# A change to a kernel

A Trainium2 kernel in raw Bass. Each change is traced through the code before it is run; then its result is given, and at the end why.

## The inputs

From the reference program:

~~~python
D_MODEL = 2048
BATCH = 1
SEQ = 256
DEPTH = 1
GRID_W = 64
CTX_LEN = 256
N_MIXERS = 2
S5_GROUP = 16
S5_GROUPS = D_MODEL // S5_GROUP
S5_STATE = 64
S5_DT_MIN = 0.001
S5_DT_MAX = 0.1
HG_HEADS = 16
HG_DK = D_MODEL // HG_HEADS
HG_DV = D_MODEL // HG_HEADS
HG_CHUNK = 32
MLP_HIDDEN = 4 * D_MODEL
NORM_EPS = 1e-6
DEPTH_2 = 2
CONV_DIM = D_MODEL // 2
CONV_GROUPS = 8
CONV_GROUP_DIM = CONV_DIM // CONV_GROUPS
CONV_WIDTH = 31
CONV_PAD = (CONV_WIDTH - 1) // 2
SGU_DIM = D_MODEL // 2
SGU_HEADS = 8
SGU_HEAD_DIM = SGU_DIM // SGU_HEADS
CHUNK = 128
IN_DIM = 2 * CONV_DIM + 2 * SGU_DIM
MIX_DIM = CONV_DIM + SGU_DIM
FNET_GROUPS = 8
FNET_GROUP_DIM = D_MODEL // FNET_GROUPS
D_FF = ((8 * D_MODEL + 3 * 256 - 1) // (3 * 256)) * 256
N_EVEN = (DEPTH_2 + 1) // 2
N_ODD = DEPTH_2 // 2
RMS_EPS = 1e-6
LN_EPS = 1e-5
_first_inputs = second_inputs
_narrow_inputs = second_inputs
_drawn_inputs = setup_inputs
def setup_inputs(seed=0):
    out = dict(first_inputs(seed))
    for name, value in second_inputs(seed + 1).items():
        if name != "x":
            out[name + "_2"] = value
    return out
def setup_inputs(seed=0):
    import zlib
    import numpy as np
    out = dict(_drawn_inputs(seed))
    spreads = {}
    factors = {}
    for name, (base, spread) in spreads.items():
        noise = np.random.default_rng([zlib.crc32(name.encode()), seed]).standard_normal(out[name].shape)
        drawn = base * np.exp(spread * noise) if base else spread * noise
        out[name] = __import__('jax').numpy.asarray(drawn.astype(out[name].dtype))
    for name, factor in factors.items():
        out[name] = (out[name] * factor).astype(out[name].dtype)
    return out
~~~

## The kernel

This version passes the check below. Parts that the changes do not touch are left out, as marked.

~~~python
from contextlib import ExitStack
import numpy as np
import concourse.bass as bass
from concourse import mybir
F32 = mybir.dt.float32
F32R = mybir.dt.float32r
I32 = mybir.dt.int32
ALU = mybir.AluOpType
ACT = mybir.ActivationFunctionType
AX = mybir.AxisListType
P = 128
D = 2048
KT = D // P
TOK = 256
L = 8
NCH = TOK // L
GRP, NST = 16, 64
GT = P // GRP
CB = GT
NCB = KT * CB
POW = L + 1
UK, UN = 4, 512
SLOTS = 4
NT = UN // P
EPS = 1e-6
LN_EPS = 1e-5
ds = bass.ds
# ... lines 28 to 50 left out
class Chain:
    def __init__(self, eng, sem, base=0):
        self.eng, self.sem, self.n, self.base = eng, sem, 0, base
    def __call__(self, ins):
        self.n += 1
        return ins.then_inc(self.sem, 1)
    def settle(self):
        self.eng.wait_ge(self.sem, self.base + self.n)
def two_layer_kernel(nc, a, out):
    ctx = ExitStack()
    with ctx:
# ... lines 62 to 77 left out
        xin = whole("xin", [P, KT, 2 * TOK], F32R)
        consts = whole("consts", [P, 2 * P + 1])
        ident, ones, quad = consts[:, 0:P], consts[:, P:2 * P], consts[:, 2 * P:2 * P + 1]
        par = whole("par", [P, 4 * P])
        ada = whole("ada", [P, 4 * KT])
# ... lines 83 to 96 left out
        xc = s5("xc", [64, L, P])
# ... lines 98 to 100 left out
        bpow = s5("bpow", [P, 2, CB, P])
        cpow_at = s5.at
        cpow = [s5(f"cpow{i}", [P, 2, CB, POW * GRP]) for i in range(2)]
        craw_at = s5.at
        craw = s5("craw", [P, 2, 2, NST])
# ... lines 106 to 120 left out
        zt = s5("zt", [NCH, L, P])
# ... lines 122 to 173 left out
        ps = [acc[:, i, :] for i in range(8)]
# ... lines 175 to 177 left out
        xch = [ctx2.rearrange("(c j) d -> c j d", j=L), x2.rearrange("(c j) d -> c j d", j=L)]
        w_mod = a["w_mod"][0].rearrange("(k p) n -> p k n", p=P)
        c_view = [a["s5_c_re"][0].rearrange("d (k g) h p -> k (g h) d p", g=GT),
# ... lines 181 to 222 left out
        x_tile, c_tile = sem("x_tile"), sem("c_tile")
        xt_scaled, xt_done = sem("xt_scaled"), sem("xt_done")
        u_tr, u_sb = sem("u_tr"), sem("u_sb")
        v_done, s_done, y_done = sem("v_done"), sem("s_done"), sem("y_done")
        y_gelu, zt_tr, zt_sb, z_tr, z_hi, z_lo = (sem(n) for n in ("y_gelu", "zt_tr", "zt_sb", "z_tr", "z_hi", "z_lo"))
        c_sel, c_sb, cpow_done = sem("c_sel"), sem("c_sb"), sem("cpow_done")
        k_done, r_sb, r_out, t_in = sem("k_done"), sem("r_sb"), sem("r_out"), sem("t_in")
        bpow_done, e_tr, e_sb, bd_sb = sem("bpow_done"), sem("e_tr"), sem("e_sb"), sem("bd_sb")
        ada_sb, ada_col, ada_done = sem("ada_sb"), sem("ada_col"), sem("ada_done")
        dve_step, pool_step = sem("dve_step"), sem("pool_step")
# ... lines 233 to 287 left out
        def GEMM_SP(sp):
            def unit(u, slot, src, k, col, early=None):
# ... lines 290 to 293 left out
                sp.dma_start(raw[:, slot, :, :], src[:, ds(k * UK, UK), ds(col, UN)]).then_inc(raw_ready[slot], 16)
# ... lines 295 to 299 left out
            sp.wait_ge(z_lo, KT)
            sp.wait_ge(ada_done, KT)
# ... lines 302 to 309 left out
            with sp.Fori(0, MLP_PARTS) as q:
                with sp.Fori(0, 4) as i:
                    block_(32 * q + (4 * i + MLP[0]), w_in, q * (4 * UN) + i * UN)
                with sp.Fori(0, 4) as i:
                    block_(32 * q + (4 * i + (MLP[0] + 16)), w_out, i * UN, q * 4)
            with sp.Fori(0, 8) as i:
                block_(4 * i + AB_IN[0], w_ab_in, i * UN)
# ... lines 317 to 319 left out
            with sp.Fori(0, 4) as i:
                block_(4 * i + AB_OUT[0], w_ab_out, i * UN)
            def ffn(l, base):
                with sp.Fori(0, FULL) as q:
                    with sp.Fori(0, 4) as i:
                        block_(48 * q + (8 * i + base), w_gate[l], q * (4 * UN) + i * UN)
                        block_(48 * q + (8 * i + (base + 4)), w_up[l], q * (4 * UN) + i * UN)
                    with sp.Fori(0, 4) as i:
                        block_(48 * q + (4 * i + (base + 32)), w_down[l], i * UN, q * 4)
                b2 = base + 48 * FULL
                with sp.Fori(0, REST) as i:
                    block_(8 * i + b2, w_gate[l], i * UN + FULL * 4 * UN)
                    block_(8 * i + (b2 + 4), w_up[l], i * UN + FULL * 4 * UN)
                b3 = b2 + 8 * REST
                for v in range(4 * REST):
                    unit(b3 + v, v % SLOTS, w_down[l], 4 * FULL + v % REST, v // REST * UN)
# ... lines 336 to 339 left out
            with sp.Fori(1, 4) as i:
                block_(4 * i + FNET[0], w_fnet, i * UN)
            ffn(1, FFN1[0])
            for t in range(4):
                dh, th = divmod(t, 2)
                sp.wait_ge(final_sb, t + 1)
                sp.dma_start(out[0, th * P:(th + 1) * P, dh * (D // 2):(dh + 1) * (D // 2)],
                             out_rows[:, t, :]).then_inc(out_done, 16)
            sp.wait_ge(out_done, 64)
        def GEMM_PE(pe):
            def block_(u, blk, half, operand, ready=None, units=4, slot0=0):
                pe.wait_ge(folded, blk + 1)
                for k in range(units):
# ... lines 353 to 356 left out
                    for q in range(UK):
                        for n in range(NT):
                            w = slice(q * UN + n * P, q * UN + (n + 1) * P)
# ... lines 360 to 381 left out
            def mixer():
                pe.wait_ge(folded, AB_OUT[1] + 2)
                pe.wait_ge(sgu_in, 32)
                for h in range(8):
                    ins = pe.transpose(ps[5 + h // 4][:, h % 4 * P:(h % 4 + 1) * P], wsr[:, h, :], ident)
# ... lines 387 to 406 left out
                for n in range(2):
                    for h in range(8):
                        ins = pe.transpose(ps[2 * n + h // 4][:, h % 4 * P:(h % 4 + 1) * P], z[:, 24 + h, n * P:(n + 1) * P], ident)
# ... lines 410 to 412 left out
                for h in range(8):
                    for n in range(2):
                        o = ps[4 + h // 2][:, h % 2 * TOK + n * P:h % 2 * TOK + (n + 1) * P]
                        pe.matmul(o, ident[0:8, h:h + 1].broadcast_to([8, P]), sgub[:, :], start=True, stop=False)
# ... lines 417 to 447 left out
            def ffn(base, x0, hid0):
                u0, b0 = base
                def gate_up(u, blk):
                    block_(u, blk, 0, xin, xin_from(x0))
                    block_(u + 4, blk + 1, 1, xin)
# ... lines 453 to 466 left out
            pe.wait_ge(z_lo, KT)
            pe.wait_ge(ada_done, KT)
            for k in range(KT):
                for t in range(2):
                    ins = pe.transpose(ps[k // 2][:, k % 2 * TOK + t * P:k % 2 * TOK + (t + 1) * P], x_rows[:, t, k * P:(k + 1) * P], ident)
                if k % 8 == 7:
                    ins.then_inc(x_rows_tr, 1)
            with pe.Fori(0, 4) as i:
                for j in range(2):
                    block_(8 * i + 4 * j, 2 * i + j, j, xin)
            seam(SEAMS[0])
            with pe.Fori(0, MLP_PARTS) as q:
                with pe.Fori(0, 2) as i:
                    for j in range(2):
                        block_(32 * q + (8 * i + (MLP[0] + 4 * j)), 8 * q + (2 * i + (MLP[1] + j)), j, xin, xin_from(X_SEAM[0]))
# ... lines 482 to 485 left out
            with pe.Fori(0, 4) as i:
                for j in range(2):
                    block_(8 * i + (AB_IN[0] + 4 * j), 2 * i + (AB_IN[1] + j), j, xin, xin_from(X_SEAM[1]))
            mixer()
            with pe.Fori(0, 2) as i:
                for j in range(2):
                    block_(8 * i + (AB_OUT[0] + 4 * j), 2 * i + (AB_OUT[1] + j), j, xin, xin_from(X_MIX))
# ... lines 493 to 496 left out
            with pe.Fori(0, 2) as i:
                for j in range(2):
                    block_(8 * i + (FNET[0] + 4 * j), 2 * i + (FNET[1] + j), j, xin,
# ... lines 500 to 503 left out
            for t in range(4):
                dh, th = divmod(t, 2)
                for k in range(8):
                    pe.wait_ge(xn_ready, NCK * 5 + 2 * dh + k // 4 + 1)
                    ins = pe.transpose(ps[2 * t + k // 4][:, k % 4 * P:(k % 4 + 1) * P], hf[:, 8 * dh + k, th * P:(th + 1) * P], ident)
                ins.then_inc(final_tr, 1)
        def GEMM_ACT(act):
            def split_unit(u, slot, dma, early=False):
# ... lines 512 to 514 left out
                act.activation(w_hi[:, slot, :], raw[:, slot, :, :].rearrange("p k n -> p (k n)"), ACT.Copy).then_inc(hi_ready, 1)
# ... lines 516 to 519 left out
            def seam(s):
# ... lines 521 to 531 left out
                if s.to_xin:
                    for c in range(NCK):
# ... lines 534 to 539 left out
                        act.activation(xin[:, CH * c:CH * (c + 1), 0:TOK], hf[:, CH * c:CH * (c + 1), :], ACT.Copy).then_inc(xin_hi, 1)
            def hidden(n, chunk, half):
                act.wait_ge(h_ready, n + 1)
                act.activation(hid[:, ds(CH * chunk, CH) if not isinstance(chunk, int) else slice(CH * chunk, CH * (chunk + 1)), 0:TOK],
                               tmp[:, half], ACT.Copy).then_inc(hid_hi, 1)
# ... lines 545 to 563 left out
            act.wait_ge(z_lo, KT)
            act.wait_ge(ada_done, KT)
# ... lines 566 to 595 left out
            act.activation(wst[:, :, :], acc[:, 5:7, :].rearrange("p b (h q) -> p (b h) q", q=P), ACT.Copy).then_inc(ws_sb, 1)
# ... lines 597 to 605 left out
            act.activation(vt[:, :, :, :].rearrange("p n h c -> p (n h c)"), acc[:, 0:4, :].rearrange("p b n -> p (b n)"), ACT.Copy).then_inc(v_sb, 1)
            act.wait_ge(conv_normed, 1)
            for c in range(2):
                for k in range(CH * c, CH * (c + 1)):
                    ins = act.activation(z[:, k, :], z[:, k, :], ACT.Silu, bias=par[:, cols["cln_b"] + k:cols["cln_b"] + k + 1],
                                         scale=par[:, cols["cln_g"] + k:cols["cln_g"] + k + 1])
                ins.then_inc(conv_out, 1)
            for c in range(2):
                act.wait_ge(conv_out, c + 1)
                act.activation(xin[:, CH * c:CH * (c + 1), 0:TOK], z[:, CH * c:CH * (c + 1), :], ACT.Copy).then_inc(xin_hi, 1)
            for c in range(2):
                act.wait_ge(gated, c + 1)
                act.activation(xin[:, CH * (c + 2):CH * (c + 3), 0:TOK], z[:, 16 + CH * c:16 + CH * (c + 1), :], ACT.Copy).then_inc(xin_hi, 1)
# ... lines 619 to 625 left out
            for g in range(8):
                act.wait_ge(f2_done, g + 1)
                act.activation(xin[:, 2 * g:2 * g + 2, 0:TOK], ps[4 + g % 2].rearrange("p (k t) -> p k t", k=2), ACT.Copy).then_inc(f_hi, 1)
# ... lines 629 to 634 left out
            for t in range(4):
                act.wait_ge(final_tr, t + 1)
                act.activation(out_rows[:, t, :], acc[:, 2 * t:2 * t + 2, :].rearrange("p b n -> p (b n)"), ACT.Copy).then_inc(final_sb, 1)
        def GEMM_DVE(dve):
            MUL, ADD, SUB = ALU.mult, ALU.add, ALU.subtract
            def split(grp, slots=range(SLOTS)):
                for slot in slots:
                    dve.wait_ge(hi_ready, 4 * grp + (slot + 1))
                    dve.tensor_tensor(w_lo[:, slot, :], raw[:, slot, :, :].rearrange("p k n -> p (k n)"),
                                      w_hi[:, slot, :].bitcast(F32), SUB).then_inc(lo_ready, 1)
# ... lines 645 to 648 left out
            def chunk(c):
                return slice(CH * c, CH * (c + 1)) if isinstance(c, int) else ds(CH * c, CH)
            def rest(dst, src, k, done):
                return dve.tensor_tensor(dst[:, k, TOK:2 * TOK], src, dst[:, k, 0:TOK].bitcast(F32), SUB).then_inc(done, 1)
# ... lines 653 to 657 left out
            def seam(s):
                n = s.n
                if s.post:
                    dve.wait_ge(y_sum, n + 1)
                    rsqrt(n + 1, ps[0][:, 0:TOK], 0, y_ms, y_root, y_rs, D, EPS)
# ... lines 663 to 669 left out
                rsqrt(n + 1, ps[1][:, 0:TOK], 1, x_ms, x_root, x_rs, D, EPS)
                for c in range(NCK + 1):
# ... lines 672 to 675 left out
                    if c and s.to_xin:
                        dve.wait_ge(xin_hi, s.x0 + c)
                        rest(xin, hf[:, chunk(c - 1), :], chunk(c - 1), xin_ready)
# ... lines 679 to 730 left out
            dve.wait_ge(ada_done, KT)
            dve.tensor_tensor(coef[:, 0:KT], ada[:, 0:KT], par[:, cols["mix_post"]:cols["mix_post"] + KT], MUL)
            dve.tensor_tensor(coef[:, 2 * KT:3 * KT], ada[:, 3 * KT:4 * KT], par[:, cols["mlp_post"]:cols["mlp_post"] + KT], MUL)
            dve.scalar_tensor_tensor(coef[:, KT:2 * KT], ada[:, 2 * KT:3 * KT], 1.0, par[:, cols["mlp_pre"]:cols["mlp_pre"] + KT],
# ... lines 735 to 765 left out
            def tap(w, k):
                x = conv_in[:, k, ds(w, TOK)]
                c = par[:, ds(8 * w + (cols["dw_w"] + k), 1)]
                dve.wait_ge(conv_dve, CONV_DVE * w + (k + 1 - CONV_DVE))
                dve.scalar_tensor_tensor(z[:, k, :], x, c, z[:, k, :], MUL, ADD).then_inc(conv_dve, 1)
            def taps(first, last):
                with dve.Fori(first, last) as w:
                    for k in range(CONV_DVE):
                        tap(w, k)
            with dve.Fori(0, 2) as i:
                for j in range(2):
                    split(2 * i + (G + 1 + j))
                    fold(8 * i + (AB_IN[0] + 4 * j + 4), j, z[:, ds(8 * i + 4 * j, 4), :])
            for j in range(4):
                split(G + 5 + j)
                fold(AB_IN[0] + 16 + 4 * j + 4, j % 2, z[:, 16 + 4 * j:20 + 4 * j, :])
                if j == 0:
                    dve.wait_ge(conv_in_ready, 1)
                    dve.wait_ge(pad_zero, 1)
                    for k in range(CONV_DVE):
                        dve.tensor_scalar(z[:, k, :], conv_in[:, k, 0:TOK], par[:, cols["dw_w"] + k:cols["dw_w"] + k + 1],
                                          par[:, cols["dw_b"] + k:cols["dw_b"] + k + 1], MUL, ADD).then_inc(conv_dve, 1)
# ... lines 788 to 798 left out
            dve.tensor_tensor(zv, zv, wide(rs[:, 1, :]), SUB).then_inc(v_centred, 1)
# ... lines 800 to 805 left out
            for k in range(8):
                ins = dve.tensor_scalar(z[:, 24 + k, :], z[:, 24 + k, :], par[:, cols["sln_g"] + k:cols["sln_g"] + k + 1],
                                        par[:, cols["sln_b"] + k:cols["sln_b"] + k + 1], MUL, ADD)
# ... lines 809 to 817 left out
            for c in range(4):
                dve.wait_ge(xin_hi, X_MIX + c + 1)
                rest(xin, z[:, CH * c:CH * (c + 1), :] if c < 2 else z[:, 8 + CH * c:8 + CH * (c + 1), :], chunk(c), xin_ready)
# ... lines 821 to 832 left out
            for g in range(9):
# ... lines 834 to 839 left out
                if g:
                    dve.wait_ge(f_hi, g)
                    rest(xin, ps[4 + (g - 1) % 2].rearrange("p (k t) -> p k t", k=2), slice(2 * g - 2, 2 * g), f_lo)
            G = FNET[0] // 4
            dve.wait_ge(f2_done, 8)
            with dve.Fori(0, 2) as i:
                for j in range(2):
# ... lines 847 to 850 left out
                    for k in range(CH):
                        o = xr[:, ds(8 * i + (4 * j + k), 1), :]
                        ins = dve.scalar_tensor_tensor(o, tmp[:, j, k:k + 1, :], par[:, ds(8 * i + (cols["fnet_b"] + 4 * j + k), 1)], o, ADD, ADD)
# ... lines 854 to 857 left out
        def GEMM_POOL(pool):
# ... lines 859 to 869 left out
            for w in range(W_CONV):
                for k in range(CONV_DVE, 8):
                    x, c = conv_in[:, k, w:w + TOK], par[:, cols["dw_w"] + 8 * w + k:cols["dw_w"] + 8 * w + k + 1]
                    if w == 0:
                        pool.tensor_scalar(z[:, k, :], x, c, par[:, cols["dw_b"] + k:cols["dw_b"] + k + 1],
# ... lines 875 to 880 left out
                    step += 1
            pool.wait_ge(xin_ready, X_MIX + NCK)
            pool.memset(yflat, 0.0).then_inc(y_zero, 1)
            pool.wait_ge(f_lo, 8)
# ... lines 885 to 895 stand in the diff
            sp.dma_start(crow[0:KT, :], rows(a["c_ctx"])).then_inc(const_in, 16)
            sp.dma_start(crow[KT:2 * KT, :], rows(a["c"][0])).then_inc(const_in, 16)
            for n, v in enumerate([a["s5_a_re"], a["s5_a_im"]]):
                sp.dma_start(arow[:, n, :], v[0].rearrange("d (q s) p -> (d q) (s p)", s=2)).then_inc(s5p_in, 16)
# ... lines 900 to 905 left out
            sp.dma_start(bmod_row[:, :], a["b_mod"][0:1, 0:2 * D].broadcast_to([64, 2 * D])).then_inc(rows_in, 16)
            sp.dma_start(gain_row[:, :], a["norm_mix_pre"].broadcast_to([64, D])).then_inc(rows_in, 16)
# ... lines 908 to 911 left out
            for ri in range(2):
                sp.dma_start(craw[:, ri, :, :], c_view[ri][0]).then_inc(c_tile, 16)
# ... lines 914 to 916 left out
            sp.dma_start(rstd_x[:, :], ss_dram.rearrange("(c j) -> c j", j=L)).then_inc(ss_in, 16)
            for s in range(2):
                sp.dma_start(xc[s * NCH:(s + 1) * NCH, :, :], xch[s][:, :, 0:P]).then_inc(x_tile, 16)
            def ada_units(u0, col, first=False):
                for k in range(UK):
                    if not first:
                        sp.wait_ge(ada_unit, u0 + (k + 1 - SLOTS))
                    sp.dma_start(raw[:, k, :, :], w_mod[:, k * UK:(k + 1) * UK, ds(col, UN)]).then_inc(raw_ready[k], 16)
            ada_units(0, D, first=True)
            ada_units(4, 0)
# ... lines 927 to 955 stand in the diff
            sp.wait_ge(ss_out, 16)
            GEMM_SP(sp)
        @block.tensor
        def _(pe):
            pe.wait_ge(const_in, 16 * (3 + len(par_dma)))
            pe.wait_ge(cond_silu, 1)
            pe.transpose(ps[0][:, 0:2 * KT], crow[:, :], ident[0:2 * KT, 0:2 * KT]).then_inc(cond_tr, 1)
            for t in range(4):
                pe.transpose(ps[1][:, t * P:(t + 1) * P], prows[:, t, :], ident).then_inc(par_tr, 1)
            pe.wait_ge(s5p_in, 16 * 6)
            pe.wait_ge(ldt_wide, 1)
            for n in range(3):
                pe.transpose(ps[2][:, n * P:(n + 1) * P], arow[:, n, :], ident).then_inc(a_tr, 1)
# ... lines 969 to 978 left out
            def select_c(n):
                pe.wait_ge(c_tile, 32 * (n + 1))
                for ri in range(2):
                    for d in range(2):
                        for s in range(2):
                            ins = pe.matmul(ps[5][s * NST:(s + 1) * NST, 256 + (2 * ri + d) * 64:256 + (2 * ri + d + 1) * 64],
                                            craw[:, ri, d, :], sel_c[:, s * 64:(s + 1) * 64], start=True, stop=True)
                ins.then_inc(c_sel, 1)
            pe.wait_ge(b_sb, 4)
            select_c(0)
# ... lines 989 to 996 left out
            def ada1_pair(b, first=False):
                for half, bank in ((0, ps[0]), (1, ps[7])):
                    if not first:
                        pe.wait_ge(ada1_sb, 2 * b + half - 1)
                    ada1_block(2 * b + half, bank, None)
            ada1_pair(0, first=True)
            with pe.Fori(1, 3) as b:
# ... lines 1004 to 1009 stand in the diff
                    for r in range(4):
                        ri, cb = divmod(4 * q + r, CB)
                        ins = pe.transpose(ps[3 + q % 2][:, r * P:(r + 1) * P], bpow[:, ri, cb, :], ident)
                    ins.then_inc(e_tr, 1)
            def lag_blocks(n, buf):
                pe.wait_ge(cpow_done, n + 1)
                pe.wait_ge(bd_sb, n + 1)
                for kp in range(GT // 2):
                    for d in range(2):
                        win, to = ((0, 112), (GRP, 0))[d]
                        for ri in range(2):
                            ins = pe.matmul(ps[5][32 * kp:32 * kp + 32, to:to + P],
                                            bd[:, 4 * d + kp, ri, :, :].rearrange("p s h -> p (s h)"),
                                            buf[:, ri, 4 * d + kp, win:win + P],
                                            start=(d + ri == 0), stop=(d + ri == 2), skip_group_check=True)
# ... lines 1025 to 1037 stand in the diff
                ins.then_inc(u_tr, 1)
                pe.wait_ge(u_sb, k + 1)
                pe.wait_ge(e_sb, 4 * (k + 1))
                for ri in range(2):
                    for cb in range(CB):
                        d, kp = divmod(cb, GT // 2)
                        for s in range(2):
                            uv = u[:, 2 * kp + s, :].rearrange("p (q c) -> p q c", q=2)
# ... lines 1046 to 1060 stand in the diff
                    kp, s = divmod(g, 2)
                    o = (ps[6], ps[1])[s][:, kp * NCH:(kp + 1) * NCH]
                    pe.matmul(o, tw[:, g, :], u[:, g, NCH:2 * NCH], start=True, stop=False)
                    for d in range(2):
                        for ri in range(2):
                            sv = st[s * NST:(s + 1) * NST, ri, 4 * d + kp, :]
                            w = GRP * (1 - d)
# ... lines 1068 to 1091 stand in the diff
            act.wait_ge(const_in, 16 * (3 + len(par_dma)))
            act.activation(crow[:, :], crow[:, :], ACT.Silu).then_inc(cond_silu, 1)
            for n in range(4):
                act.wait_ge(xstat_in, 16 * (n + 1))
                act.activation(xstat[:, :], xstat[:, :], ACT.Square, accum_out=ss_sb[:, n:n + 1]).then_inc(xstat_sq, 1)
            def copy_c(n):
                act.activation(ct[:, 0, :, :].rearrange("p b h -> p (b h)"), ps[5][:, 256:384], ACT.Copy)
                act.activation(ct[:, 1, :, :].rearrange("p b h -> p (b h)"), ps[5][:, 384:512], ACT.Copy,
                               scale=-1.0).then_inc(c_sb, 1)
# ... lines 1101 to 1105 left out
            act.wait_ge(c_sel, 1)
            copy_c(0)
            def ada1_copy(b):
                for half, bank in ((0, ps[0]), (1, ps[7])):
                    act.wait_ge(ada_unit, 8 * b + 4 * half + 4)
                    act.activation(sb[:, half, ds(b * UN, UN)], bank[0:64, :], ACT.Copy).then_inc(ada1_sb, 1)
            with act.Fori(0, 3) as b:
                ada1_copy(b)
            def block_diagonal_b(n):
                for s in range(2):
                    r = slice(s * NST, (s + 1) * NST)
                    ins = act.activation(bd[r, :, :, s, :].rearrange("p b r h -> p r b h"), bb[r, :, ds(n * CB, CB), :], ACT.Copy)
                ins.then_inc(bd_sb, 1)
            def copy_e(n):
                for q in range(4):
                    act.wait_ge(e_tr, 4 * n + q + 1)
                    act.activation(ew[:, :, :, :].rearrange("p r b m -> p (r b m)")[:, q * 512:(q + 1) * 512],
                                   ps[3 + q % 2][:, :], ACT.Copy).then_inc(e_sb, 1)
            def normalise_x(n):
                act.wait_ge(x_tile, 32 * (n + 1))
                for j in range(L):
                    ins = act.activation(xt[:, :, j, :], xc[:, j, :].rearrange("c (g h) -> c g h", g=GT), ACT.Copy,
                                         scale=rstd_x[:, j:j + 1])
                ins.then_inc(xt_scaled, 1)
# ... lines 1130 to 1166 stand in the diff
            def tt(o, x, y, op):
                return dve.tensor_tensor(o, x, y, op)
            MUL, ADD, SUB = ALU.mult, ALU.add, ALU.subtract
            def cmul(c, o, x, y, t, done=None):
                c.settle()
# ... lines 1172 to 1176 left out
                c(tt(o[0], o[0], t[0], SUB))
# ... lines 1178 to 1182 left out
            c = Chain(dve, prep)
# ... lines 1184 to 1191 left out
            c(dve.tensor_copy(par[:, :], ps[1][:, :]))
# ... lines 1193 to 1199 left out
            def exp(o, x, t, ti):
# ... lines 1201 to 1203 left out
                c(dve.tensor_scalar(t[0], t[0], MAGIC, -126.0, SUB, ALU.max))
# ... lines 1205 to 1227 left out
            c(dve.tensor_scalar(T[8], T[8], MAGIC, None, SUB))
# ... lines 1229 to 1240 left out
            dve.tensor_scalar(rstd_x[:, :], rstd_x[:, :], 1.0 / D, EPS, MUL, ADD).then_inc(ss_ready, 1)
# ... lines 1242 to 1268 left out
            c(dve.tensor_scalar(T[14], lam[0], 1.0, None, SUB))
# ... lines 1270 to 1280 left out
            c(tt(T[20], T[20], T[21], SUB))
# ... lines 1282 to 1300 left out
            c(tt(bb[:, 0], bb[:, 0], btmp[:, 1], SUB))
# ... lines 1302 to 1322 left out
            powers([ab[:, 2], ab[:, 3]], uu, L)
            cmul(c, un, [ab[:, 2, :, L - 1], ab[:, 3, :, L - 1]], uu, T[16:18])
            c.settle()
            powers([ab[:, 0], ab[:, 1]], un, L)
            c(dve.memset(bd[:, :, :, :, :].rearrange("p b r s h -> p (b r s h)"), 0.0))
# ... lines 1328 to 1334 stand in the diff
                    t = [mz[:, ri].rearrange("p b n -> p (b n)").rearrange("p (b j h) -> p b j h", b=4, j=L) for ri in range(2)]
                    pw = []
                    for ri in range(2):
                        v = lp[:, ri, ds(n * CB + 4 * d, 4), d:d + L]
                        pw.append(v.unsqueeze(3).broadcast_to([P, 4, L, GRP]))
                    bv = [bb[:, ri, ds(n * CB + 4 * d, 4), :].unsqueeze(2).broadcast_to([P, 4, L, GRP]) for ri in range(2)]
                    cmul(c, o, pw, bv, t, bpow_done if d else None)
            def phases(c, n):
                a_, b_ = [[ab[:, 2 * w + ri, ds(n * CB, CB), :] for ri in range(2)] for w in range(2)]
                a_ = [v.unsqueeze(3).broadcast_to([P, CB, L, L]) for v in a_]
                b_ = [v.unsqueeze(2).broadcast_to([P, CB, L, L]) for v in b_]
                v4 = lambda w: [w[:, ri].rearrange("p b (x y) -> p b x y", x=L) for ri in range(2)]
                cmul(c, v4(pt), a_, b_, v4(mz))
                c(tt(r8[:, :, :], r8all[:, ds(n * CB, CB)].unsqueeze(2).broadcast_to([P, CB, 2 * NCH]),
                     mask.unsqueeze(1).broadcast_to([P, CB, 2 * NCH]), MUL))
                c.settle()
            def copy_lags(c, n):
                dve.wait_ge(k_done, n + 1)
# ... lines 1353 to 1355 left out
                dve.scalar_tensor_tensor(mid, eye, par[:, ds(n + cols["s5_d"], 1)], mid, MUL, ADD).then_inc(r_sb, 1)
            c0 = Chain(dve, dve_step)
            dve.wait_ge(tables_ready, 1)
            powers_of_b(c0, 0)
# ... lines 1360 to 1403 stand in the diff
            def tt(o, x, y, op):
                return pool.tensor_tensor(o, x, y, op)
            MUL, ADD, SUB = ALU.mult, ALU.add, ALU.subtract
            def powers_of_c(c, n, buf):
                def pw(ri, flat=False):
                    v = lp[:, :, :, :].rearrange("p r b m -> p (r b) m")[:, ds(n * CB + NCB * ri, CB), :] if flat else lp[:, ri, ds(n * CB, CB), :]
                    return v.unsqueeze(3).broadcast_to([P, CB, POW, GRP])
                def cv(ri):
                    return ct[:, ri].unsqueeze(2).broadcast_to([P, CB, POW, GRP])
                o = [buf[:, ri].rearrange("p b (m h) -> p b m h", m=POW) for ri in range(2)]
                t = ptmp[:, :, :].rearrange("p b (m h) -> p b m h", m=POW)
                for ri in range(2):
                    c(tt(t, cv(1 - ri), pw(1, flat=ri == 1), MUL))
                    c(tt(o[ri], cv(ri), pw(0), MUL))
                    c.settle()
                    ins = tt(o[ri], o[ri], t, (ADD, SUB)[ri])
                    if ri == 0:
                        c(ins)
                        c.settle()
                ins.then_inc(cpow_done, 1)
            def modulation(n, r):
                v = sb[:, :, :].rearrange("c r d -> c (r d)")[:, ds(n * P + r * D, P)]
                return v.rearrange("c (g h) -> c g h", g=GT).unsqueeze(1).broadcast_to([64, L, GT, GRP])
            xt_tok = xt[:, :, :, :].rearrange("c g j h -> c j g h")
            def scale(c, n):
                pool.wait_ge(xt_scaled, n + 1)
# ... lines 1430 to 1432 left out
            c = Chain(pool, pool_prep)
            pool.wait_ge(tables_ready, 1)
            pool.wait_ge(c_sb, 1)
            powers_of_c(c, 0, cpow[0])
            pool.wait_ge(rows_in, 32)
            for b in range(D // UN):
                pool.wait_ge(ada1_sb, 2 * b + 2)
                sc, sh = sb[:, 0, b * UN:(b + 1) * UN], sb[:, 1, b * UN:(b + 1) * UN]
                c(tt(sc, sc, bmod_row[:, D + b * UN:D + (b + 1) * UN], ADD))
# ... lines 1442 to 1444 left out
                c(tt(sc, sc, gain_row[:, b * UN:(b + 1) * UN], MUL))
                c.settle()
                tt(sh, sh, bmod_row[:, b * UN:(b + 1) * UN], ADD).then_inc(mod_ready, 1)
            pool.wait_ge(mod_ready, D // UN)
            c = Chain(pool, pool_step)
# ... lines 1450 to 1464 stand in the diff
def kernel(**inputs):
    from concourse.bacc import Bacc
    from concourse.bass_utils import run_bass_kernel_spmd
    arrays = {name: value for name, value in inputs.items() if value.size}
# ... lines 1469 to 1472 left out
    out = nc.dram_tensor("out_0_dram", (1, TOK, D), F32, kind="ExternalOutput").ap()
# ... lines 1474 to 1476 left out
~~~

## The check

Each version is built for the chip and then run in the instruction-level simulator with its race detector on. The run must end, and the outputs must be finite and agree with the reference within bounds. A version can fail by a data race, a semaphore race, a deadlock, NaN or inf, wrong values, a read of memory that it has not written, or a refusal by the build. The simulator fills memory that was never written with NaN and refuses most reads of bytes that still belong to an earlier tile.

## Change 1, to the kernel above

~~~diff
--- before.py
+++ after.py
@@ -885,11 +885,13 @@
             pool.memset(yflat, 0.0).then_inc(y_zero, 1)
         block = ctx.enter_context(nc.Block())
         def s5_loop(eng, tile):
-            with eng.Fori(0, KT // 2 - 1) as i:
-                tile(2 * i, 0, True, True)
-                tile(2 * i + 1, 1, True, True)
-            tile(KT - 2, 0, True, False)
-            tile(KT - 1, 1, False, False)
+            tile(0, 0, KT - 1, False)
+            tile(1, 1, KT - 2, True)
+            with eng.Fori(1, KT // 2 - 2) as i:
+                tile(2 * i, 0, KT, True)
+                tile(2 * i + 1, 1, KT, True)
+            for k in range(KT - 4, KT):
+                tile(k, k % 2, KT - 1 - k, True)
         @block.sync
         def _(sp):
             sp.dma_start(consts[:, :], a["c_main"]).then_inc(const_in, 16)
@@ -927,29 +929,42 @@
             for b in range(1, 4):
                 ada_units(8 * b, b * UN + D)
                 ada_units(8 * b + 4, b * UN)
-            def toeplitz(n):
+            def load_c(n):
+                for ri in range(2):
+                    sp.dma_start(craw[:, ri, :, :], c_view[ri][n]).then_inc(c_tile, 16)
+            def load_x(n):
+                for s in range(2):
+                    sp.dma_start(xc[s * NCH:(s + 1) * NCH, :, :], xch[s][:, :, ds(n * P, P)]).then_inc(x_tile, 16)
+            def toeplitz(n, first=False):
+                if not first:
+                    sp.wait_ge(t_in, 16 * L * n)
                 sp.wait_ge(r_sb, n + 1)
                 sp.dma_start(r_dram.rearrange("g h m -> (g h) m"), rw[:, :]).then_inc(r_out, 16)
                 sp.wait_ge(r_out, 16 * (n + 1))
+                if not first:
+                    sp.wait_ge(y_done, n)
                 for j in range(L):
                     sp.dma_start(tw[j * GRP:(j + 1) * GRP, :, :],
                                  r_dram[:, :, (L - 1 - j) * GRP:(2 * L - 1 - j) * GRP].rearrange("g h m -> h g m")
                                  ).then_inc(t_in, 16)
-            toeplitz(0)
             sp.wait_ge(c_sel, 1)
-            for ri in range(2):
-                sp.dma_start(craw[:, ri, :, :], c_view[ri][1]).then_inc(c_tile, 16)
-            def tile(k, _, nxt, nxt2):
-                if nxt2:
-                    sp.wait_ge(c_sel, k + 2)
-                    for ri in range(2):
-                        sp.dma_start(craw[:, ri, :, :], c_view[ri][k + 2]).then_inc(c_tile, 16)
-                ada_units(4 * k + 32, k * UN + 2 * D)
-                if nxt:
-                    sp.wait_ge(xt_scaled, k + 1)
-                    for s in range(2):
-                        sp.dma_start(xc[s * NCH:(s + 1) * NCH, :, :], xch[s][:, :, ds((k + 1) * P, P)]).then_inc(x_tile, 16)
-                    sp.wait_ge(y_done, k + 1)
+            load_c(1)
+            toeplitz(0, first=True)
+            ada_units(32, 2 * D)
+            sp.wait_ge(xt_scaled, 1)
+            load_x(1)
+            sp.wait_ge(c_sel, 2)
+            load_c(2)
+            def tile(k, _, left, before):
+                if left >= 2:
+                    sp.wait_ge(xt_scaled, k + 2)
+                    load_x(k + 2)
+                if left >= 1:
+                    ada_units(4 * k + 36, (k + 1) * UN + 2 * D)
+                if left >= 3:
+                    sp.wait_ge(c_sel, k + 3)
+                    load_c(k + 3)
+                if left >= 1:
                     toeplitz(k + 1)
             s5_loop(sp, tile)
             sp.wait_ge(r_out, 16 * KT)
@@ -1004,6 +1019,10 @@
                 ada1_pair(b)
             def transpose_e(n):
                 pe.wait_ge(bpow_done, n + 1)
+                if not isinstance(n, int) or n > 0:
+                    pe.wait_ge(e_sb, 4 * n)
+                    if not isinstance(n, int) or n > 1:
+                        pe.wait_ge(zt_sb, n - 1)
                 for q in range(4):
                     if q >= 2:
                         pe.wait_ge(e_sb, 4 * n + q - 1)
@@ -1025,13 +1044,18 @@
                 ins.then_inc(k_done, 1)
             transpose_e(0)
             lag_blocks(0, cpow[0])
+            pe.wait_ge(c_sb, 1)
+            select_c(1)
             ada1_pair(3)
-            def tile(k, b, nxt, _):
-                if nxt:
-                    pe.wait_ge(r_sb, k + 1)
-                    select_c(k + 1)
+            def output_transposes(n):
+                pe.wait_ge(zt_sb, n + 1)
+                for i in range(L):
+                    ins = pe.matmul(ps[6][:, 256 + i * NCH:256 + (i + 1) * NCH], zt[:, i, :], ident[0:NCH, 0:NCH], start=True, stop=True)
+                ins.then_inc(z_tr, 1)
+            def tile(k, b, left, before):
                 pe.wait_ge(xt_done, k + 1)
-                pe.wait_ge(z_lo, k)
+                if before:
+                    pe.wait_ge(z_lo, k - 1) if not isinstance(k, int) or k > 1 else None
                 for g in range(GT):
                     ins = pe.matmul(ps[6][:, g * 64:(g + 1) * 64], xt[:, g, :, :].rearrange("c j h -> c (j h)"), ident[0:64, 0:64],
                                     start=True, stop=True)
@@ -1046,15 +1070,23 @@
                             ins = pe.matmul(ps[1 + ri][s * NST:(s + 1) * NST, cb * 64:(cb + 1) * 64],
                                             ew[:, ri, cb, s * NST:(s + 1) * NST], uv[:, :, ::-1] if d else uv, start=True, stop=True)
                 ins.then_inc(v_done, 1)
-                if isinstance(k, int) or True:
+                if before:
+                    output_transposes(k - 1)
+                if before:
+                    pe.wait_ge(ada_sb, k)
+                else:
                     pe.wait_ge(ada1_sb, 8)
-                    pe.wait_ge(ada_sb, k)
                 for kk in range(UK):
                     pe.wait_ge(raw_ready[kk], 16 * (k + 9))
                     for q in range(UK):
                         ins = pe.matmul(ps[0][32 * q:32 * q + 32, :], cond[:, kk * UK + q, 32:64], raw[:, kk, q, :],
                                         start=(kk == 0), stop=(kk == UK - 1))
                     ins.then_inc(ada_unit, 1)
+                if left >= 1:
+                    transpose_e(k + 1)
+                if left >= 2:
+                    pe.wait_ge(c_sb, k + 2)
+                    select_c(k + 2)
                 pe.wait_ge(s_done, k + 1)
                 pe.wait_ge(t_in, 16 * L * (k + 1))
                 for g in range(GT):
@@ -1068,24 +1100,22 @@
                             ins = pe.matmul(o, cpow[b][s * NST:(s + 1) * NST, ri, 4 * d + kp, w:w + P],
                                             sv[:, ::-1] if d else sv, start=False, stop=(d + ri == 2))
                 ins.then_inc(y_done, 1)
+                if left >= 1:
+                    pe.wait_ge(r_sb, k + 1)
+                    lag_blocks(k + 1, cpow[1 - b])
                 pe.wait_ge(y_gelu, k + 1)
                 for g in range(GT):
                     kp, s = divmod(g, 2)
                     ins = pe.transpose(ps[3 + g // 4][0:NCH, (g % 4) * P:(g % 4 + 1) * P], ysb[:, s, kp, :], ident)
                 ins.then_inc(zt_tr, 1)
-                pe.wait_ge(zt_sb, k + 1)
-                for i in range(L):
-                    ins = pe.matmul(ps[6][:, 256 + i * NCH:256 + (i + 1) * NCH], zt[:, i, :], ident[0:NCH, 0:NCH], start=True, stop=True)
-                ins.then_inc(z_tr, 1)
                 pe.wait_ge(ada_sb, k + 1)
-                pe.wait_ge(ada_done, k)
+                if before:
+                    pe.wait_ge(ada_done, k)
                 for r in range(NT):
                     ins = pe.matmul(ps[7][:, r:r + 1], adarow[:, r * P:(r + 1) * P], quad, start=True, stop=True)
                 ins.then_inc(ada_col, 1)
-                if nxt:
-                    transpose_e(k + 1)
-                    lag_blocks(k + 1, cpow[1 - b])
             s5_loop(pe, tile)
+            output_transposes(KT - 1)
             GEMM_PE(pe)
         @block.scalar
         def _(act):
@@ -1130,37 +1160,54 @@
             act.wait_ge(tables_ready, 1)
             block_diagonal_b(0)
             copy_e(0)
+            act.wait_ge(c_sel, 2)
+            act.wait_ge(cpow_done, 1)
+            copy_c(1)
+            act.wait_ge(k_done, 1)
+            block_diagonal_b(1)
             ada1_copy(3)
             act.wait_ge(rstd_ready, 1)
             normalise_x(0)
-            def tile(k, b, nxt, _):
+            def copy_output(n):
+                act.wait_ge(z_tr, n + 1)
+                act.activation(xin[:, ds(n, 1), 0:TOK].rearrange("p o (c i) -> p (o i) c", i=L),
+                               ps[6][:, 256:512].rearrange("p (i c) -> p i c", i=L), ACT.Copy).then_inc(z_hi, 1)
+            def tile(k, b, left, before):
                 act.wait_ge(u_tr, k + 1)
+                if before:
+                    act.wait_ge(y_done, k)
                 act.activation(u[:, :, :].rearrange("p g c -> p (g c)"), ps[6][:, :], ACT.Copy).then_inc(u_sb, 1)
-                if nxt:
-                    act.wait_ge(c_sel, k + 2)
-                    act.wait_ge(cpow_done, k + 1)
-                    copy_c(k + 1)
-                    act.wait_ge(k_done, k + 1)
-                    block_diagonal_b(k + 1)
+                if left >= 1:
                     normalise_x(k + 1)
+                if before:
+                    copy_output(k - 1)
                 act.wait_ge(ada_unit, 32 + 4 * (k + 1))
-                act.wait_ge(ada_col, k)
+                if before:
+                    act.wait_ge(ada_col, k)
                 act.activation(adarow[:, :], ps[0][:, :], ACT.Copy).then_inc(ada_sb, 1)
+                if left >= 1:
+                    act.wait_ge(v_done, k + 1)
+                    copy_e(k + 1)
+                if left >= 2:
+                    act.wait_ge(c_sel, k + 3)
+                    act.wait_ge(cpow_done, k + 2)
+                    copy_c(k + 2)
                 act.wait_ge(y_done, k + 1)
                 for s in range(2):
                     ins = act.activation(ysb[:, s, :, :].rearrange("p k c -> p (k c)"), (ps[6], ps[1])[s][:, 0:P], ACT.Gelu_apprx_tanh)
                 ins.then_inc(y_gelu, 1)
+                if left >= 2:
+                    act.wait_ge(k_done, k + 2)
+                    block_diagonal_b(k + 2)
                 act.wait_ge(zt_tr, k + 1)
+                if before:
+                    act.wait_ge(z_tr, k)
                 for half in range(2):
                     ins = act.activation(zt[:, :, half * 64:(half + 1) * 64].rearrange("c i (g h) -> c g i h", g=4),
                                          ps[3 + half][0:NCH, :].rearrange("c (g i h) -> c g i h", g=4, i=L), ACT.Copy)
                 ins.then_inc(zt_sb, 1)
-                act.wait_ge(z_tr, k + 1)
-                act.activation(xin[:, ds(k, 1), 0:TOK].rearrange("p o (c i) -> p (o i) c", i=L),
-                               ps[6][:, 256:512].rearrange("p (i c) -> p i c", i=L), ACT.Copy).then_inc(z_hi, 1)
-                if nxt:
-                    copy_e(k + 1)
             s5_loop(act, tile)
+            copy_output(KT - 1)
             GEMM_ACT(act)
         @block.vector
         def _(dve):
@@ -1328,7 +1375,6 @@
             c.settle()
             dve.tensor_copy(T[0], T[1]).then_inc(tables_ready, 1)
             mzf = [mz[:, ri].rearrange("p b n -> p (b n)") for ri in range(2)]
-            bpf = [bpow[:, 0, 4 * h:4 * h + 4, :].rearrange("p b n -> p (b n)") for h in range(2)]
             def powers_of_b(c, n):
                 for d in range(2):
                     o = [bpow[:, ri, 4 * d:4 * d + 4, :].rearrange("p b (j h) -> p b j h", j=L)[:, :, ::-1] for ri in range(2)]
@@ -1360,44 +1406,52 @@
             dve.wait_ge(bpow_done, 1)
             phases(c0, 0)
             copy_lags(c0, 0)
-            first_steps, tile_steps = c0.n, 8 + 5 + 11 + 8
-            def tile(k, b, nxt, _):
+            first_steps, tile_steps = c0.n, 32
+            def finish(n):
+                dve.wait_ge(ada_col, n + 1)
+                tt(ada[:, ds(n * NT, NT)], ps[7][:, 0:NT], par[:, ds(n * NT, NT)], ADD).then_inc(ada_done, 1)
+                dve.wait_ge(z_hi, n + 1)
+                vw = lambda v: v.rearrange("p o (c i) -> p (o i) c", i=L)
+                tt(vw(xin[:, ds(n, 1), TOK:2 * TOK]), ps[6][:, 256:512].rearrange("p (i c) -> p i c", i=L),
+                   vw(xin[:, ds(n, 1), 0:TOK].bitcast(F32)), SUB).then_inc(z_lo, 1)
+            def tile(k, b, left, before):
                 c = Chain(dve, dve_step, first_steps + k * tile_steps)
+                if left >= 1:
+                    dve.wait_ge(e_tr, 4 * (k + 1))
+                    powers_of_b(c, k + 1)
+                    dve.wait_ge(bpow_done, k + 2)
                 dve.wait_ge(v_done, k + 1)
                 vr, vi = ps[1][:, :], ps[2][:, :]
                 co, si = [pt[:, ri].rearrange("p b n -> p (b n)") for ri in range(2)]
                 c(tt(mzf[0], vr, co, MUL))
-                c(tt(bpf[0], vi, si, MUL))
                 c(tt(mzf[1], vi, co, MUL))
-                c(tt(bpf[1], vr, si, MUL))
-                c.settle()
-                c(tt(mzf[0], mzf[0], bpf[0], ADD))
-                c(tt(mzf[1], mzf[1], bpf[1], SUB))
+                c.settle()
+                c(tt(vi, vi, si, MUL))
+                c(tt(vr, vr, si, MUL))
+                c.settle()
+                c(tt(mzf[0], mzf[0], vi, ADD))
+                c(tt(mzf[1], mzf[1], vr, SUB))
                 c.settle()
                 for ri in range(2):
                     c(dve.tensor_tensor_scan(mzf[ri], r8[:, :, :].rearrange("p b n -> p (b n)"), mzf[ri], 0.0, MUL, ADD))
                 c.settle()
-                dve.wait_ge(y_done, k)
+                if before:
+                    dve.wait_ge(y_done, k)
                 z = [mz[:, ri, :, NCH - 1:2 * NCH - 1] for ri in range(2)]
                 w = [pt[:, ri, :, NCH - 1:2 * NCH - 1] for ri in range(2)]
-                t = [bpow[:, ri, :, 0:NCH] for ri in range(2)]
+                t = [ps[1 + ri].rearrange("p (b n) -> p b n", b=CB)[:, :, 0:NCH] for ri in range(2)]
                 cmul(c, [st[:, 0], st[:, 1]], z, w, t, s_done)
-                if nxt:
+                if left >= 1:
                     dve.wait_ge(s_done, k + 1)
-                    powers_of_b(c, k + 1)
-                    dve.wait_ge(bpow_done, k + 2)
                     phases(c, k + 1)
-                dve.wait_ge(ada_col, k + 1)
-                tt(ada[:, ds(k * NT, NT)], ps[7][:, 0:NT], par[:, ds(k * NT, NT)], ADD).then_inc(ada_done, 1)
-                dve.wait_ge(z_hi, k + 1)
-                vw = lambda v: v.rearrange("p o (c i) -> p (o i) c", i=L)
-                tt(vw(xin[:, ds(k, 1), TOK:2 * TOK]), ps[6][:, 256:512].rearrange("p (i c) -> p i c", i=L),
-                   vw(xin[:, ds(k, 1), 0:TOK].bitcast(F32)), SUB).then_inc(z_lo, 1)
-                if nxt:
+                if before:
+                    finish(k - 1)
+                if left >= 1:
                     dve.wait_ge(r_out, 16 * (k + 1))
                     copy_lags(c, k + 1)
                     assert c.n == tile_steps, c.n
             s5_loop(dve, tile)
+            finish(KT - 1)
             GEMM_DVE(dve)
         @block.gpsimd
         def _(pool):
@@ -1450,15 +1504,19 @@
             scale(c, 0)
             c.settle()
             shift(0)
+            pool.wait_ge(c_sb, 2)
+            powers_of_c(c, 1, cpow[1])
             first, tile_steps = c.n, 6
-            def tile(k, b, nxt, _):
-                if nxt:
-                    c = Chain(pool, pool_step, first + k * tile_steps)
-                    pool.wait_ge(c_sb, k + 2)
-                    pool.wait_ge(y_done, k)
+            def tile(k, b, left, before):
+                c = Chain(pool, pool_step, first + k * tile_steps)
+                if left >= 1:
                     scale(c, k + 1)
-                    powers_of_c(c, k + 1, cpow[1 - b])
+                    c.settle()
                     shift(k + 1)
+                if left >= 2:
+                    pool.wait_ge(c_sb, k + 3)
+                    pool.wait_ge(y_done, k + 1)
+                    powers_of_c(c, k + 2, cpow[b])
                     assert c.n == tile_steps, c.n
             s5_loop(pool, tile)
             GEMM_POOL(pool)
~~~

### Trace

1. Hunks in order.
- `s5_loop`: tiles 0 and 1 peeled, Fori(1, 6) gives k=2..11, tiles 12..15 unrolled. Arguments become `left` and `before`.
- SP: `load_c`, `load_x`, `toeplitz` with waits on `t_in`, `y_done`; loads run further ahead (craw, xc, raw, tw, r_dram).
- `transpose_e`: added `e_sb` and `zt_sb` waits (banks 3, 4).
- PE: `select_c(1)` before the loop, `output_transposes` one tile late (bank 6, upper half), `select_c(k + 2)` (bank 5), `lag_blocks(k + 1)` after y.
- ACT: copies moved (ct, bd, ew, xin); u and zt got new waits.
- DVE: `bpf` gone, products in banks 1 and 2, `powers_of_b` first, `finish` one tile late.
- Pool: `powers_of_c` one tile earlier into `cpow[b]`.

2. Loop coverage. Tiles 0, 1, 2..11, 12..15 are all sixteen, with parity k % 2. In the Fori `left`=KT=16 while the true value at k=11 is 4, so every `left >= 3` test agrees. Tile 12 has 3, tile 13 has 2, tile 14 has 1, tile 15 has 0.

3. Step counts. DVE: powers 11, rotation 4+2+2=8, cmul 5, then the 8 shared by phases and copy_lags, sum 32, the old sum 8+5+11+8. Pool: scale and powers_of_c still make 6. The base `first = c.n` is taken after the extra `powers_of_c(c, 1, cpow[1])`. Settles therefore match.

4. Could SP hang? Tile 0: `xt_scaled` 2 comes from ACT tile 0 after `u_tr` 1. `ada_units(36)` waits for `ada_unit` 33..36, which are PE tile 0's units. `c_sel` 3 comes from `select_c(2)` in PE tile 0, whose `c_tile` 96 comes from `load_c(2)` before the loop. `toeplitz(1)` waits `t_in` 128, `r_sb` 2 and `y_done` 1, all reachable. Middle tile k=5: `load_c(8)` after `c_sel` 8, set by `select_c(7)` in PE tile 5, whose craw came from SP tile 4. Last: tile 14 does the ada units and `toeplitz(15)`; tile 15 does nothing. There is no cycle.

5. Could the other engines hang? PE tile 0 transposes e(1) after `bpow_done` 2; DVE makes that first, after `e_tr` 4. ACT's `copy_e(1)` waits `v_done` 1. Pool tile 0 needs `c_sb` 3, which ACT posts after `c_sel` 3 and `cpow_done` 2 (Pool's prologue). `lag_blocks(1)` needs `cpow_done` 2, `bd_sb` 2 and `r_sb` 1, all from prologues. DVE `finish(0)` in tile 1 needs `z_tr` 1, which PE issues before waiting on `s_done` 2. No cycle appears.

6. Is bank 3/4 reused safely? `transpose_e(k + 1)` waits `zt_sb` k, so tile k-1's reader is done; n=1 has no earlier `zt` reader. The output transposes then overwrite e(k+1) after `y_gelu` k+1, and the gelu follows `copy_e(k + 1)` in ACT's strict FIFO. ew is rewritten after `v_done`. That holds.

7. SBUF reuse. u waits `y_done` k; ysb follows `zt_tr` k; zt waits `z_tr` k; adarow waits `ada_col` k; cpow[b] waits `y_done` k+1; bd waits `k_done` k+2; ct waits `cpow_done` k+2; tw waits `y_done` n; r_dram waits `t_in`. bpow waits `e_tr` 4(k+1). mz is free after the phases of the previous tile, whose settle precedes. Each is closed.

8. New PSUM operands on DVE. `tt(vi, vi, si, MUL)` has one PSUM input, an fp32 output, and follows a settle after `mzf[1]` read vi. t in banks 1 and 2 is [P, 8, 32], inside 512 columns. The rest of cmul is partly left out; printed `o[0], o[0], t[0]` mixes SBUF with PSUM. PE re-enters bank 1 only after `s_done`. Legal as printed.

9. Bank 5, prologue. The removed `pe.wait_ge(r_sb, k + 1)` guarded `select_c`. Now PE runs `lag_blocks(0, ...)`, incrementing `k_done` to 1, then `wait_ge(c_sb, 1)`, already met by `copy_c(0)`, then `select_c(1)`, which writes `ps[5]` columns 256..511. What holds that behind DVE's `copy_lags(c0, 0)`, which reads bank 5 after `k_done` 1? `c_tile` 64 comes from `load_c(1)`, now issued before `toeplitz(0)` and behind `c_sel` 1 only. Nothing orders the two. Columns are disjoint (lags use 0..239), but all four quadrants of the bank are shared. The Trainium skill's PSUM page makes a TensorE write against a VectorE read in one bank × quadrant a collision even at disjoint columns.

10. Does the same occur in the loop? `select_c(k + 2)` in tile k follows `transpose_e(k + 1)`, whose `bpow_done` k+2 is made after `copy_lags(k)`, so that pair is ordered. But `lag_blocks(k + 1)` writes bank 5 while ACT's `copy_c(k + 2)` may still read it: PE waits `bd_sb` k+2, `cpow_done` k+2 and `r_sb` k+1, all from before that copy. `c_sb` k+3 is waited only in the next tile. This pair is unordered too.

11. Bank 6, tile k=1. DVE posts `s_done` 2, then runs phases, then `finish(0)` reads `ps[6][:, 256:512]`. PE, released by the same `s_done` and by `t_in`, writes y to `ps[6][:, 0:128]`. `z_lo` is waited only at a later tile's start. ACT's gelu can also read bank 6 beside `finish`. The previous order finished z before anything else entered bank 6; now the two uses overlap by design.

12. Weighing. Byte-wise orders and counts all close, and no hang or wrong value shows. What remains is three sets of unordered accesses by two engines in one PSUM bank and quadrant. The earliest is `select_c(1)` against `copy_lags(c0, 0)`, likely to overlap because both start from the end of `lag_blocks(0)`. The surrounding code otherwise keeps engines apart by bank. If only overlapping bytes were compared the version would run clean, which is the main doubt. The forecast is a race report for a bank conflict in `ps[5]`, with `ps[6]` behind it.

Verdict before the run: it fails with a data race (chance of passing: 39 in 100).

### Result

The version deadlocked.

~~~text
DeadlockException: Deadlock detected!
simulate(): machine quiescent with 49 timeline(s) still parked — deadlock:
  core 0 I-10105: parked on SemWait { wait: SyncWait { sync_type: semaphore, id: 137, ant_name: Some("v_done"), wait_mode: sem_ge_imm, wait_value: Some(1), wait_reg: None }, receive_overhead_ns: 7 }
  core 0 I-12998: parked on SemWait { wait: SyncWait { sync_type: semaphore, id: 128, ant_name: Some("ada1_sb"), wait_mode: sem_ge_imm, wait_value: Some(8), wait_reg: None }, receive_overhead_ns: 35 }
[cut]
~~~

## Trying a fix

The message, cut after two waits, shows `v_done` at 1, the wait of DVE's tile 0, and `ada1_sb` at 8, likely Pool's last wait on that semaphore. Both lie behind a circle. SP's `ada_units(8 * b + 4, b * UN)` at b=3 waits for `ada_unit` 25 to 28, which come from the first half of `ada1_pair(3)`. The change put `select_c(1)` ahead of that pair on PE, and `select_c(1)` waits for `c_tile` 64. That count needs `load_c(1)`, which SP issues only after those units. ACT then stays at `c_sel` 2, before `ada1_copy(3)`. The repair must let PE consume units 24 to 31 before it asks for the second craw load. Exchanging the two PE calls does so and keeps the early selection; moving the load on SP would disturb more waits.

~~~diff
--- before.py
+++ after.py
@@ -1046,6 +1046,6 @@
             lag_blocks(0, cpow[0])
             pe.wait_ge(c_sb, 1)
+            ada1_pair(3)
             select_c(1)
-            ada1_pair(3)
             def output_transposes(n):
                 pe.wait_ge(zt_sb, n + 1)
~~~

`ada1_pair(3)` needs only `ada1_sb` 5 and 6 and SP's raw loads, so `ada_unit` reaches 32, SP issues `load_c(1)`, and `c_sel` 2 releases ACT. No count changes. Tile 0 and the later tiles recount without a second circle, and the byte ranges stay ordered. The remaining risk is the shared banks 5 and 6, which the deadlock may have hidden: the accesses there touch disjoint columns, so a detector that compares bytes passes them. Chance of passing: 82 in 100.

The patched version failed with a data race.

~~~text
PsumBankConflict: PSUM bank conflict (core 0): PE WRITE(acc) and the earlier DVE READ(acc) both use PSUM bank 5, partitions 0-31, and nothing orders them: the earlier instruction is DVE instruction #202 and engine PE is only synchronized with DVE instructions through #194. Two engines may not access one 2048-byte PSUM bank within the same 32-partition quadrant at the same time, reads included and whether or not their bytes overlap (here partitions 0-127 on DVE and 0-63 on PE): the bank is one single-ported RAM per partition and the hardware does not arbitrate. On trn2 the NEFF runs to completion and NRT reports TRAINIUM_NC_ERROR_TYPE_PSUM_COLLISION (NRT_EXEC_COMPLETED_WITH_ERR, code 1004), a colliding read can return corrupted data and a colliding Activation or DVE write is mostly dropped; measured for every pairing of a PE write, an Activation read or write and a DVE read or write in one block, clean across quadrants and across banks. Order the two with a semaphore wait, or put them on different banks. (neuron-cc's scheduler fences such pairs, in a pass concourse does not run; Tile 
~~~

### A second try, on top of the first

The first fault is gone: the deadlock no longer appears, and the bank sharing it hid now shows. The message, cut at its end, sets a PE write on partitions 0-63 of bank 5 against an earlier DVE read. That width fits `select_c(1)`, and the read is `copy_lags(c0, 0)`, as step 9 found; the change dropped the `r_sb` wait. At least two more pairs share a bank. `lag_blocks(k + 1)` can meet ACT's `copy_c(k + 2)` in bank 5, because `c_sb` k+3 is awaited a tile late. The y matmuls can meet DVE's `finish(k - 1)` in bank 6, because only `z_lo` k-1 was awaited. PE needs `r_sb` 1, `c_sb` k+3 and `z_lo` k before these writes. Waits on PE order each pair and leave the new order of work standing.

~~~diff
--- before.py
+++ after.py
@@ -1047,4 +1047,5 @@
             pe.wait_ge(c_sb, 1)
             ada1_pair(3)
+            pe.wait_ge(r_sb, 1)
             select_c(1)
             def output_transposes(n):
@@ -1089,4 +1090,6 @@
                     select_c(k + 2)
                 pe.wait_ge(s_done, k + 1)
+                if before:
+                    pe.wait_ge(z_lo, k)
                 pe.wait_ge(t_in, 16 * L * (k + 1))
                 for g in range(GT):
@@ -1103,4 +1106,6 @@
                 if left >= 1:
                     pe.wait_ge(r_sb, k + 1)
+                    if left >= 2:
+                        pe.wait_ge(c_sb, k + 3)
                     lag_blocks(k + 1, cpow[1 - b])
                 pe.wait_ge(y_gelu, k + 1)
~~~

Each new wait counts a finished access of the bank that PE enters next. `r_sb` 1 needs only `k_done` 1; `z_lo` k needs `ada_col` k and `z_hi` k, both reachable before y; `c_sb` k+3 needs `c_sel` k+3 and `cpow_done` k+2, both posted earlier. So no circle forms, and the guards skip the tiles without a producer. Banks 0 to 4 and 7 recount as ordered. What remains is a conflict in a left-out line. Chance of passing: 85 in 100.

The patched version passed the check.

The runs confirm the circle and its cure, and then the `ps[5]` conflict. No run tested the `c_sb` and `z_lo` hunks singly, and the patched version was not run on a chip. The patch cures the faults but gives up an overlap: y of tile k waits for `finish(k - 1)`, queued behind `phases(c, k + 1)`. Moving `finish` ahead of `phases` is another place. "dropped the `r_sb` wait" holds only for the place before `select_c`: the wait now stands before `lag_blocks`. The first try's "units 24 to 31" asks too much: SP waits for `ada_unit` 28 at most, so units 24 to 27, the first half of the pair, open the circle. The lines in which `copy_lags` reads `ps[5]` and those of `ada1_block` are left out, so that read and the eight increments per pair are inferred from the printed waits and from the patches that worked.

## Why change 1 failed

The rule of the first fault comes from the code: an engine queue stops at its first unmet wait, and a cycle of such waits never ends. Before the change, `ada1_pair(3)` ran ahead of PE's loop and `select_c(1)` came in tile 0, so PE asked for no second craw load while SP still waited on the pairs. A chip would hang too, since the semaphore waits are the program's own.

The rule of the second is the message's and the Trainium skill's on PSUM: two engines need an order in one bank and quadrant, even at disjoint columns. The old tile had it at all three places. `pe.wait_ge(r_sb, k + 1)` stood before `select_c(k + 1)`. The `bd_sb` count that `lag_blocks` awaits was posted behind `copy_c(k + 1)` in ACT's queue. `pe.wait_ge(z_lo, k)` stood at the tile's start. A chip would report a collision where such accesses meet.

The trace in hindsight. Step 4 asked about SP only inside the loop, and step 5 leaned on "all from prologues", assuming that every prologue finishes. Their conclusions, "There is no cycle" and "No cycle appears", were therefore false. Step 9 was false on one point: it called `load_c(1)` "behind `c_sel` 1 only", though the `ada_units` calls printed just above it wait up to `ada_unit` 28. Pairs 0 to 2 give 24 increments at eight per pair, so the 25th was missing.

Step 12 was wrong that no hang shows. Its doubt whether only overlapping bytes are compared is settled: once the deadlock was gone, the checker reported a bank conflict in `ps[5]`, the pair that step 9 named. The pairs of steps 10 and 11 are unordered by the code and were never reported; the patched version orders them as well.

To carry over. When work is moved ahead of other work, as here from a loop into a prologue, list every engine's waits there in order with their counts, and check that each load the moved work needs is not queued behind a wait that only later work of the same engine can meet. Then check that the moved work is still ordered behind the other engines' last use of each PSUM bank and quadrant it enters.
